# A change to a kernel

A Trainium2 kernel in Tile. Each change is traced through the code before it is run; then its result is given, and at the end why.

## The inputs

From the reference program:

~~~python
D_MODEL = 1024
BATCH = 1
SEQ = 512
DEPTH = 1
ATTN_HEADS = 8
ATTN_HEAD_DIM = 64
ATTN_V_DIM = 2 * ATTN_HEAD_DIM
Q_BLOCK = 128
NUM_BUCKETS = 32
MAX_DISTANCE = 128
SSM_EXPAND = 2
SSM_D_INNER = SSM_EXPAND * D_MODEL
SSM_HEAD_DIM = 64
SSM_HEADS = SSM_D_INNER // SSM_HEAD_DIM
SSM_GROUPS = 4
SSM_HEADS_PER_GROUP = SSM_HEADS // SSM_GROUPS
SSM_STATE = 128
SSM_CONV = 4
SSM_CHUNK = 128
D_FF = 2816
FFN_CONV = 3
RMS_EPS = 1e-6
SUBLN_EPS = 1e-5
Q_COLS = ATTN_HEADS * 2 * ATTN_HEAD_DIM
K_COLS = ATTN_HEADS * 2 * ATTN_HEAD_DIM
V_COLS = ATTN_HEADS * ATTN_V_DIM
Z_COLS = SSM_D_INNER
BC_COLS = SSM_GROUPS * SSM_STATE
XBC_COLS = SSM_D_INNER + 2 * BC_COLS
DT_COLS = SSM_HEADS
GATE_COLS = 2 * D_MODEL
IN_COLS = Q_COLS + K_COLS + V_COLS + Z_COLS + XBC_COLS + DT_COLS + GATE_COLS
kernel_name = "hybrid_diffattn_mamba2_gated_convffn"
~~~

The reference program's inputs, by name, type and shape:

~~~text
x: float32 [1, 512, 1024]
rel_bias: float32 [32, 8]
norm_mix_g: float32 [1, 1024]
w_in: float32 [1, 1024, 10272]
q_norm_g: float32 [1, 64]
k_norm_g: float32 [1, 64]
lambda_q1: float32 [1, 64]
lambda_k1: float32 [1, 64]
lambda_q2: float32 [1, 64]
lambda_k2: float32 [1, 64]
attn_subln_g: float32 [1, 128]
conv_ssm_w: float32 [1, 4, 3072]
conv_ssm_b: float32 [1, 3072]
dt_bias: float32 [1, 32]
a_log: float32 [1, 32]
d_skip: float32 [1, 32]
ssm_norm_g: float32 [1, 2048]
w_proj_attn: float32 [1, 1024, 1024]
w_proj_ssm: float32 [1, 2048, 1024]
w_out: float32 [1, 1024, 1024]
norm_ffn_g: float32 [1, 1024]
w_up: float32 [1, 1024, 5632]
conv_ffn_w: float32 [1, 3, 5632]
conv_ffn_b: float32 [1, 5632]
w_down: float32 [1, 2816, 1024]
~~~

## The kernel

This version passes the check below. Parts that the changes do not touch are left out, as marked.

~~~python
import math
from contextlib import ExitStack
import numpy as np
import concourse.bass as bass
import concourse.tile as tile
from concourse import mybir
from concourse._compat import with_exitstack
F32 = mybir.dt.float32
F32R = mybir.dt.float32r
I32 = mybir.dt.int32
AF = mybir.ActivationFunctionType
ALU = mybir.AluOpType
AX = mybir.AxisListType
PSUM = bass.MemoryType.PSUM
DRAM = bass.MemoryType.DRAM
P = 128
S = 512
D = 1024
NK = 8
NCH = 4
NG = 4
HPG = 8
NH = 8
DFF_T = 22
NEG = -1.0e30
LAM_INIT = 0.8 - 0.6 * math.exp(-0.3 * 0)
C_G1 = 0
C_CW = C_G1 + 8
C_CB = C_CW + 96
C_G2 = C_CB + 24
C_FW = C_G2 + 8
C_FB = C_FW + 132
C_SG = C_FB + 44
C_QG = C_SG + 1
C_KG = C_QG + 1
C_N = C_KG + 1
class Weights:
    def __init__(self, tc, ctx, ws, ahead):
        self.nc, self.tc, self.ws, self.ahead = tc.nc, tc, ws, ahead
        self.raw = ctx.enter_context(tc.tile_pool(name="wraw", bufs=3))
        self.parts = ctx.enter_context(tc.tile_pool(name="wparts", bufs=4))
        self.at = 0
    def next(self):
        nc = self.nc
        with self.tc.high_priority(offset=self.ahead):
            raw = self.raw.tile([P, 1024], F32, name="wr")
            nc.sync.dma_start(out=raw, in_=self.ws[self.at])
            hi = self.parts.tile([P, 1024], F32R, name="wh")
            nc.scalar.copy(out=hi, in_=raw)
            lo = self.parts.tile([P, 1024], F32R, name="wl")
            nc.vector.tensor_sub(out=lo, in0=raw, in1=hi.bitcast(F32))
        self.at += 1
        return hi, lo
@with_exitstack
def block_kernel(ctx, tc, xt, ws, cols, heads, lams, dskip, ssmg, relb, ident_d, ut_d, onehot_d, mline_d, out):
    nc = tc.nc
    V, A, G, T = nc.vector, nc.scalar, nc.gpsimd, nc.tensor
    const = ctx.enter_context(tc.tile_pool(name="const", bufs=1))
    small = ctx.enter_context(tc.tile_pool(name="small", bufs=4))
    dram = ctx.enter_context(tc.tile_pool(name="scratch", bufs=1, space=DRAM))
    mm = ctx.enter_context(tc.tile_pool(name="mm", bufs=3, space=PSUM))
    tpp = ctx.enter_context(tc.tile_pool(name="tpp", bufs=2, space=PSUM))
    sm_ctx = ExitStack()
    sm = sm_ctx.enter_context(tc.tile_pool(name="sm", bufs=3, space=PSUM, reuse_waits="tile"))
    def cst(name, shape, src):
        t = const.tile(shape, F32, name=name)
        nc.sync.dma_start(out=t, in_=src)
        return t
    def rsqrt(v, out_t, n, scale=None):
        it = small.tile([P, 16], I32, name="rsi")[:, :n]
        y = small.tile([P, 16], F32, name="rsy")[:, :n]
        t = small.tile([P, 16], F32, name="rst")[:, :n]
        V.tensor_scalar(out=it, in0=v.bitcast(I32), scalar1=1, scalar2=None, op0=ALU.logical_shift_right)
        V.tensor_scalar(out=y.bitcast(I32), in0=it, scalar1=-1, scalar2=0x5F3759DF, op0=ALU.mult, op1=ALU.add)
        for step in range(3):
            V.scalar_tensor_tensor(out=t, in0=y, scalar=-0.5, in1=y, op0=ALU.mult, op1=ALU.mult)
            V.tensor_mul(out=t, in0=t, in1=v)
            V.scalar_tensor_tensor(out=out_t if step == 2 else y, in0=t, scalar=1.5, in1=y, op0=ALU.add, op1=ALU.mult)
    ident = const.tile([P, P], F32, name="ident")
    ones = const.tile([P, P], F32, name="ones")
    pc = const.tile([P, C_N], F32, name="pc")
    W = Weights(tc, ctx, ws, 600)
    xg_ctx = ExitStack()
    xg_pool = xg_ctx.enter_context(tc.tile_pool(name="xg", bufs=1))
    xH = [xg_pool.tile([P, S], F32R, name=f"xH{k}") for k in range(NK)]
    xL = [xg_pool.tile([P, S], F32R, name=f"xL{k}") for k in range(NK)]
    nc.sync.dma_start(out=pc, in_=cols)
    V.memset(ones, 1.0)
    def row_scale(ssq, col, bc):
        ps = tpp.tile([P, S], F32, name="tp")
        for t in range(4):
            T.matmul(ps[:, t:t + 1], lhsT=ssq[:, t * P:(t + 1) * P], rhs=ones[:, 0:1], start=True, stop=True)
        v = small.tile([P, 4], F32, name="rsv")
        V.tensor_scalar(out=v, in0=ps[:, 0:4], scalar1=1.0 / D, scalar2=1e-6, op0=ALU.mult, op1=ALU.add)
        rsqrt(v, col, 4)
        pb = tpp.tile([P, S], F32, name="tp")
        for t in range(4):
            dg = small.tile([P, P], F32, name="diag")
            V.tensor_scalar(out=dg, in0=ident, scalar1=col[:, t:t + 1], scalar2=None, op0=ALU.mult)
            T.matmul(pb[:, t * P:(t + 1) * P], lhsT=ones, rhs=dg, start=True, stop=True)
        A.copy(out=bc, in_=pb)
    r_col = const.tile([P, 4], F32, name="r_col")
    rh_col = const.tile([P, 4], F32, name="rh_col")
    r_bc = const.tile([P, S], F32, name="r_bc")
    with tc.tile_pool(name="x0", bufs=1, side="right", reuse_waits="tile") as x0:
        ssq = x0.tile([P, S], F32, name="ssq")
        prev = None
        for k in range(NK):
            xk = x0.tile([P, S], F32, name=f"x{k}")
            nc.sync.dma_start(out=xk, in_=xt[:, k])
            if k == 1:
                nc.sync.dma_start(out=ident, in_=ident_d)
            A.activation(out=xH[k], in_=xk, func=AF.Identity, scale=pc[:, C_G1 + k:C_G1 + k + 1], bias=0.0)
            V.scalar_tensor_tensor(out=xL[k], in0=xk, scalar=pc[:, C_G1 + k:C_G1 + k + 1], in1=xH[k].bitcast(F32),
                                   op0=ALU.mult, op1=ALU.subtract)
            sq = x0.tile([P, S], F32, name="sq", bufs=3)
            A.activation(out=sq, in_=xk, func=AF.Square)
            if prev is None:
                prev = sq
            else:
                G.tensor_add(out=ssq, in0=prev, in1=sq)
                prev = ssq
        row_scale(ssq, r_col, r_bc)
    V.tensor_scalar(out=rh_col, in0=r_col, scalar1=0.5, scalar2=None, op0=ALU.mult)
    ut = cst("ut", [P, P], ut_d)
    hd = cst("hd", [32, 2], heads)
    dsk = cst("dsk", [P, 32], dskip.partition_broadcast(P))
    hw = const.tile([P, 120], F32, name="hw")
    V.tensor_scalar(out=hw, in0=pc[:, C_CW:C_CW + 120], scalar1=0.5, scalar2=None, op0=ALU.mult)
    def ctile(get, n, rH, rL):
        ps = mm.tile([P, S], F32, name="mm")
        for k in range(n):
            h, l = get(k)
            T.matmul(ps, lhsT=h, rhs=rH(k), start=(k == 0), stop=False)
            T.matmul(ps, lhsT=h, rhs=rL(k), start=False, stop=False)
            T.matmul(ps, lhsT=l, rhs=rH(k), start=False, stop=(k == n - 1))
        return ps
    def in_ctile():
        h, l = W.next()
        return ctile(lambda k: (h[:, k * P:(k + 1) * P], l[:, k * P:(k + 1) * P]), NK,
                     lambda k: xH[k], lambda k: xL[k])
    def in_block(done):
        u = [W.next() for _ in range(2)]
        for t in range(4):
            ps = mm.tile([P, S], F32, name="mm")[:, :256]
            for k in range(NK):
                h, l = (w[:, (k % 4) * 256:(k % 4 + 1) * 256] for w in u[k // 4])
                sl = slice(t * P, (t + 1) * P)
                T.matmul(ps, lhsT=xH[k][:, sl], rhs=h, start=(k == 0), stop=False)
                T.matmul(ps, lhsT=xH[k][:, sl], rhs=l, start=False, stop=False)
                T.matmul(ps, lhsT=xL[k][:, sl], rhs=h, start=False, stop=(k == NK - 1))
            done(t, ps)
    qcol = const.tile([P, 4, NCH, 32], F32, name="qcol")
    etot = const.tile([P, 32, NCH], F32, name="etot")
    cum_d = dram.tile([NG, NCH, HPG, P], F32, name="cum_d")
    etot_d = dram.tile([32, NCH], F32, name="etot_d")
    ps_dt = in_ctile()
    with tc.tile_pool(name="dtp", bufs=1, side="right", reuse_waits="tile") as dp:
        def rt(name):
            return dp.tile([32, S], F32, name=name)
        nega = dp.tile([32, 1], F32, name="nega")
        tmp, ab, e, u = rt("tmp"), rt("ab"), rt("e"), rt("u")
        dtr, adt, cum, ecum, dtw = rt("dtr"), rt("adt"), rt("cum"), rt("ecum"), rt("dtw")
        one_r = rt("one_r")
        G.memset(one_r, 1.0)
        V.tensor_mul(out=tmp, in0=ps_dt[0:32, :], in1=r_bc[0:32, :])
        A.activation(out=ab, in_=tmp, func=AF.Abs, bias=hd[:, 0:1], scale=1.0)
        A.activation(out=e, in_=ab, func=AF.Exp, scale=-1.0)
        V.tensor_scalar(out=u, in0=e, scalar1=1.0, scalar2=None, op0=ALU.add)
        A.activation(out=ab, in_=u, func=AF.Ln)
        V.scalar_tensor_tensor(out=u, in0=u, scalar=-1.0, in1=e, op0=ALU.add, op1=ALU.subtract)
        V.tensor_sub(out=ab, in0=ab, in1=u)
        V.tensor_scalar(out=tmp, in0=tmp, scalar1=hd[:, 0:1], scalar2=0.0, op0=ALU.add, op1=ALU.max)
        V.tensor_add(out=dtr, in0=tmp, in1=ab)
        A.activation(out=nega, in_=hd[:, 1:2], func=AF.Exp)
        V.tensor_scalar(out=adt, in0=dtr, scalar1=nega[:, 0:1], scalar2=-1.0, op0=ALU.mult, op1=ALU.mult)
        for c in range(NCH):
            sl = slice(c * P, (c + 1) * P)
            V.tensor_tensor_scan(out=cum[:, sl], data0=one_r[:, sl], data1=adt[:, sl], initial=0.0,
                                 op0=ALU.mult, op1=ALU.add)
        for g in range(NG):
            nc.sync.dma_start(out=cum_d[g].rearrange("c h l -> h c l"),
                              in_=cum[g * HPG:(g + 1) * HPG, :].rearrange("h (c l) -> h c l", c=NCH))
        A.activation(out=ecum, in_=cum, func=AF.Exp)
        for c in range(NCH):
            sl = slice(c * P, (c + 1) * P)
            A.activation(out=dtw[:, sl], in_=cum[:, sl], func=AF.Exp, scale=-1.0, bias=cum[:, c * P + P - 1:c * P + P])
        V.tensor_mul(out=dtw, in0=dtw, in1=dtr)
        nc.sync.dma_start(out=etot_d, in_=ecum.rearrange("h (c l) -> h c l", c=NCH)[:, :, P - 1])
        nc.sync.dma_start(out=etot, in_=etot_d.partition_broadcast(P))
        pq = sm.tile([P, S], F32, name="sm")
        for i, src in enumerate((dtr, cum, ecum, dtw)):
            for c in range(NCH):
                o = (i * NCH + c) * 32
                T.transpose(out=pq[:, o:o + 32], in_=src[:, c * P:(c + 1) * P], identity=ident[0:32, 0:32])
        A.copy(out=qcol.rearrange("p a c h -> p (a c h)"), in_=pq)
    c01 = const.tile([P, 2], F32, name="c01")
    gqk = const.tile([P, 1], F32, name="gqk")
    bias_d = dram.tile([P, NH, 256], F32, name="bias_d")
    line_d = dram.tile([NH, 384], F32, name="line_d")
    with tc.tile_pool(name="attb", bufs=1, side="right", reuse_waits="tile") as bp:
        rb = bp.tile([32, NH], F32, name="rb")
        nc.sync.dma_start(out=rb, in_=relb)
        rb31 = bp.tile([32, NH], F32, name="rb31")
        nc.sync.dma_start(out=rb31, in_=relb[31].partition_broadcast(32))
        oh = bp.tile([32, 384], F32, name="oh")
        nc.sync.dma_start(out=oh, in_=onehot_d)
        ml = bp.tile([NH, 384], F32, name="ml")
        nc.sync.dma_start(out=ml, in_=mline_d)
        V.tensor_sub(out=rb, in0=rb, in1=rb31)
        pl = sm.tile([P, S], F32, name="sm")
        T.matmul(pl[0:NH, 0:384], lhsT=rb, rhs=oh, start=True, stop=True)
        V.tensor_add(out=ml, in0=ml, in1=pl[0:NH, 0:384])
        nc.sync.dma_start(out=line_d, in_=ml)
        t0 = bp.tile([P, NH, 256], F32, name="t0")
        nc.sync.dma_start(out=t0, in_=bass.AP(tensor=line_d.tensor, offset=line_d.offset,
                                              ap=[[1, P], [384, NH], [1, 256]]))
        rev = bass.AP(tensor=t0.tensor, offset=t0.offset + 255, ap=[list(t0.ap[0]), [256, NH], [-1, 256]])
        tr = bp.tile([P, NH, 256], F32, name="tr")
        V.tensor_copy(out=tr, in_=rev)
        nc.sync.dma_start(out=bias_d, in_=tr)
        lm = bp.tile([P, 4, 64], F32, name="lm")
        nc.sync.dma_start(out=lm, in_=lams.partition_broadcast(P))
        lp = bp.tile([P, 2, 64], F32, name="lp")
        V.tensor_mul(out=lp, in0=lm[:, 0::2, :], in1=lm[:, 1::2, :])
        ls = bp.tile([P, 2], F32, name="ls")
        V.tensor_reduce(out=ls, in_=lp, axis=AX.X, op=ALU.add)
        A.activation(out=ls, in_=ls, func=AF.Exp)
        V.memset(c01[:, 0:1], 1.0)
        V.scalar_tensor_tensor(out=c01[:, 1:2], in0=ls[:, 1:2], scalar=-LAM_INIT, in1=ls[:, 0:1],
                               op0=ALU.add, op1=ALU.subtract)
        V.scalar_tensor_tensor(out=gqk, in0=pc[:, C_QG:C_QG + 1], scalar=0.125, in1=pc[:, C_KG:C_KG + 1],
                               op0=ALU.mult, op1=ALU.mult)
    mid_ctx = ExitStack()
    accp = mid_ctx.enter_context(tc.tile_pool(name="accp", bufs=1, side="right", reuse_waits="tile"))
    acc = [accp.tile([P, S], F32, name=f"acc{c}") for c in range(8)]
    ssd_ctx = ExitStack()
    sp = ssd_ctx.enter_context(tc.tile_pool(name="ssd", bufs=2, side="right", reuse_waits="tile"))
    def bch(colt, q, c, g):
        return colt[:, q, c, g * HPG:(g + 1) * HPG].unsqueeze(2).to_broadcast([P, HPG, 64])
    def conv_tile(ct, dst):
        ps = in_ctile()
        raw = sp.tile([P, S + 3], F32, name="raw")
        G.memset(raw[:, 0:3], 0.0)
        V.tensor_mul(out=raw[:, 3:], in0=ps, in1=r_bc)
        w = [hw[:, ct * 4 + j:ct * 4 + j + 1] for j in range(4)]
        A.activation(out=dst, in_=raw[:, 3:], func=AF.Identity, scale=w[3], bias=hw[:, 96 + ct:97 + ct])
        for j in (2, 1, 0):
            V.scalar_tensor_tensor(out=dst, in0=raw[:, j:j + S], scalar=w[j], in1=dst, op0=ALU.mult, op1=ALU.add)
        A.activation(out=raw[:, 0:S], in_=dst, func=AF.Tanh)
        V.scalar_tensor_tensor(out=dst, in0=raw[:, 0:S], scalar=1.0, in1=dst, op0=ALU.add, op1=ALU.mult)
    def ssd_in(g):
        st = {}
        todo = []
        def to_tokens(src, dst):
            tp = mm.tile([P, S], F32, name="mm")
            for c in range(NCH):
                T.transpose(out=tp[:, c * P:(c + 1) * P], in_=src[:, c * P:(c + 1) * P], identity=ident)
            for c in range(NCH):
                A.copy(out=dst(c), in_=tp[:, c * P:(c + 1) * P])
        def later(n):
            while len(todo) > n:
                to_tokens(*todo.pop(0))
        st["B"] = sp.tile([P, S], F32, name="Bc")
        conv_tile(16 + g, st["B"])
        st["C"] = sp.tile([P, S], F32, name="Cc")
        conv_tile(20 + g, st["C"])
        st["Bt"] = sp.tile([P, NCH, P], F32, name="Bt")
        todo.append((st["B"], lambda c: st["Bt"][:, c]))
        st["x"] = [sp.tile([P, S], F32, name="xtok", bufs=6) for _ in range(NCH)]
        for j in range(4):
            xc = sp.tile([P, S], F32, name="xc", bufs=3)
            conv_tile(4 * g + j, xc)
            later(1)
            todo.append((xc, lambda c, j=j: st["x"][c][:, j * P:(j + 1) * P]))
        st["z"] = [sp.tile([P, S], F32, name="sz", bufs=5) for _ in range(4)]
        for b in range(2):
            def done(t, ps):
                zs = st["z"][t][:, b * 256:(b + 1) * 256]
                zt = sp.tile([P, 256], F32, name="zt")
                A.activation(out=zs, in_=ps, func=AF.Copy, scale=rh_col[:, t:t + 1])
                A.activation(out=zt, in_=ps, func=AF.Tanh, scale=rh_col[:, t:t + 1])
                V.scalar_tensor_tensor(out=zs, in0=zt, scalar=1.0, in1=zs, op0=ALU.add, op1=ALU.mult)
                if b == 0 and t in (1, 3):
                    later(1 if t == 1 else 0)
            in_block(done)
        st["gb"] = sp.tile([P, S], F32, name="gb")
        nc.sync.dma_start(out=st["gb"], in_=ssmg[g].partition_broadcast(P))
        return st
    def ssd_core(g, st):
        yH = sp.tile([P, 4, S], F32R, name="yH", bufs=1)
        yL = sp.tile([P, 4, S], F32R, name="yL", bufs=1)
        h3 = lambda t: t.rearrange("p (h d) -> p h d", h=HPG)
        def pre(c):
            cs = slice(c * P, (c + 1) * P)
            xk = st["x"][c]
            dec = sp.tile([P, HPG, P], F32, name="dec", bufs=3)
            nc.sync.dma_start(out=dec, in_=cum_d[g, c].partition_broadcast(P))
            for h in range(HPG):
                V.tensor_scalar(out=dec[:, h], in0=dec[:, h], scalar1=qcol[:, 1, c, g * HPG + h:g * HPG + h + 1],
                                scalar2=0.0, op0=ALU.subtract, op1=ALU.min)
            A.activation(out=dec, in_=dec, func=AF.Exp)
            pcb = sm.tile([P, S], F32, name="sm")[:, :P]
            T.matmul(pcb, lhsT=st["B"][:, cs], rhs=st["C"][:, cs], start=True, stop=True)
            cb = sp.tile([P, P], F32, name="cb")
            V.tensor_mul(out=cb, in0=pcb, in1=ut)
            V.tensor_mul(out=dec, in0=dec, in1=cb.unsqueeze(1).to_broadcast([P, HPG, P]))
            xdt = sp.tile([P, S], F32, name="xdt")
            V.tensor_mul(out=h3(xdt), in0=h3(xk), in1=bch(qcol, 0, c, g))
            xw = None
            if c < NCH - 1:
                xw = sp.tile([P, S], F32, name="xw")
                G.tensor_mul(out=h3(xw), in0=h3(xk), in1=bch(qcol, 3, c, g))
            t1 = sp.tile([P, S], F32, name="t1")
            G.tensor_mul(out=h3(t1), in0=h3(xk),
                         in1=dsk[:, g * HPG:(g + 1) * HPG].unsqueeze(2).to_broadcast([P, HPG, 64]))
            return dec, xdt, xw, t1
        state = None
        nxt = pre(0)
        for c in range(NCH):
            cs = slice(c * P, (c + 1) * P)
            dec, xdt, xw, t1 = nxt
            if c > 0:
                yo = sm.tile([P, S], F32, name="sm")
                T.matmul(yo, lhsT=st["C"][:, cs], rhs=state, start=True, stop=True)
                t2 = sp.tile([P, S], F32, name="t2", bufs=1)
                V.tensor_mul(out=h3(t2), in0=h3(yo), in1=bch(qcol, 2, c, g))
                G.tensor_add(out=t1, in0=t1, in1=t2)
            if c < NCH - 1:
                pst = sm.tile([P, S], F32, name="sm")
                T.matmul(pst, lhsT=st["Bt"][:, c], rhs=xw, start=True, stop=True)
                ns = sp.tile([P, S], F32, name="state")
                if c == 0:
                    A.copy(out=ns, in_=pst)
                else:
                    G.tensor_mul(out=h3(ns), in0=h3(state),
                                 in1=etot[:, g * HPG:(g + 1) * HPG, c:c + 1].to_broadcast([P, HPG, 64]))
                    V.tensor_add(out=ns, in0=ns, in1=pst)
                state = ns
                nxt = pre(c + 1)
            yd = sm.tile([P, S], F32, name="sm")
            for h in range(HPG):
                T.matmul(yd[:, h * 64:(h + 1) * 64], lhsT=dec[:, h], rhs=xdt[:, h * 64:(h + 1) * 64],
                         start=True, stop=True)
            y = sp.tile([P, S], F32, name="y")
            V.tensor_add(out=y, in0=t1, in1=yd)
            V.tensor_mul(out=y, in0=y, in1=st["z"][c])
            ss = small.tile([P, 1], F32, name="ss")
            A.activation(out=t1, in_=y, func=AF.Square, accum_out=ss)
            v = small.tile([P, 1], F32, name="ssv")
            V.tensor_scalar(out=v, in0=ss, scalar1=1.0 / S, scalar2=1e-5, op0=ALU.mult, op1=ALU.add)
            rs = small.tile([P, 1], F32, name="ssr")
            rsqrt(v, rs, 1)
            V.scalar_tensor_tensor(out=y, in0=y, scalar=rs[:, 0:1], in1=st["gb"], op0=ALU.mult, op1=ALU.mult)
            tp = tpp.tile([P, S], F32, name="tp")
            for j in range(4):
                T.transpose(out=tp[:, j * P:(j + 1) * P], in_=y[:, j * P:(j + 1) * P], identity=ident)
            tp3 = tp.rearrange("p (j l) -> p j l", j=4)
            A.copy(out=yH[:, :, cs], in_=tp3)
            V.tensor_sub(out=yL[:, :, cs], in0=tp3, in1=yH[:, :, cs].bitcast(F32))
        return yH, yL
    def ssd_proj(g, yH, yL):
        for q in range(4):
            h, l = W.next()
            for i in range(2):
                c = 2 * q + i
                ps = ctile(lambda k: (h[:, (i * 4 + k) * P:(i * 4 + k + 1) * P], l[:, (i * 4 + k) * P:(i * 4 + k + 1) * P]),
                           4, lambda k: yH[:, k, :], lambda k: yL[:, k, :])
                if g == 0:
                    A.copy(out=acc[c], in_=ps)
                else:
                    V.tensor_add(out=acc[c], in0=acc[c], in1=ps)
    st = ssd_in(0)
    prev = None
    for g in range(NG):
        ys = ssd_core(g, st)
        if prev is not None:
            ssd_proj(g - 1, *prev)
        prev = ys
        if g + 1 < NG:
            st = ssd_in(g + 1)
    ssd_proj(NG - 1, *prev)
    ssd_ctx.close()
    ya_pool = mid_ctx.enter_context(tc.tile_pool(name="ya", bufs=1, side="right", reuse_waits="tile"))
    yaH = [ya_pool.tile([P, S], F32R, name=f"yaH{h}") for h in range(NH)]
    yaL = [ya_pool.tile([P, S], F32R, name=f"yaL{h}") for h in range(NH)]
    gp = mid_ctx.enter_context(tc.tile_pool(name="gt", bufs=1, side="right", reuse_waits="tile"))
    att_ctx = ExitStack()
    ap = att_ctx.enter_context(tc.tile_pool(name="att", bufs=2, side="right", reuse_waits="tile"))
    bias = ap.tile([P, NH, 256], F32, name="bias", bufs=1)
    nc.sync.dma_start(out=bias, in_=bias_d)
    def att_in():
        st = {}
        for nm in ("q", "k"):
            raw = ap.tile([P, 4, 4, 64], F32, name="qk", bufs=4)
            ss = ap.tile([P, 16], F32, name="qkss")
            def done(t, ps):
                A.copy(out=raw[:, t].rearrange("p a d -> p (a d)"), in_=ps)
                sq = ap.tile([P, 4, 64], F32, name="qksq")
                A.activation(out=sq.rearrange("p a d -> p (a d)"), in_=ps, func=AF.Square, scale=r_col[:, t:t + 1])
                V.tensor_reduce(out=ss[:, t * 4:(t + 1) * 4], in_=sq, axis=AX.X, op=ALU.add)
            in_block(done)
            v = small.tile([P, 16], F32, name="qkv")
            V.tensor_scalar(out=v, in0=ss, scalar1=1.0 / 64, scalar2=1e-6, op0=ALU.mult, op1=ALU.add)
            rr = small.tile([P, 16], F32, name="qkr")
            rsqrt(v, rr, 16)
            V.tensor_mul(out=rr.rearrange("p (t a) -> p t a", t=4), in0=rr.rearrange("p (t a) -> p t a", t=4),
                         in1=r_col.unsqueeze(2).to_broadcast([P, 4, 4]))
            V.tensor_mul(out=raw.rearrange("p t a d -> p (t a) d"), in0=raw.rearrange("p t a d -> p (t a) d"),
                         in1=rr.unsqueeze(2).to_broadcast([P, 16, 64]))
            st[nm] = raw
        vt = ap.tile([P, 4, 256], F32, name="vt")
        def done(t, ps):
            A.activation(out=vt[:, t], in_=ps, func=AF.Copy, scale=r_col[:, t:t + 1])
        in_block(done)
        st["v"] = vt
        return st
    pending = []
    def drain(n):
        while len(pending) > n:
            pending.pop(0)()
    def att_head(h, st):
# ... lines 423 to 425 left out
        for nm in ("q", "k"):
            tp = tpp.tile([P, S], F32, name="tp")
            for t in range(4):
                T.transpose(out=tp[:, t * P:(t + 1) * P],
                            in_=st[nm][:, t, 2 * hh:2 * hh + 2, :].rearrange("p a d -> p (a d)"), identity=ident)
            qk[nm] = ap.tile([P, S], F32, name=nm + "T")
            if nm == "q":
                A.copy(out=qk[nm], in_=tp)
            else:
                A.activation(out=qk[nm], in_=tp, func=AF.Copy, scale=gqk[:, 0:1])
        qT, kT = qk["q"], qk["k"]
        hold = {}
        def values(i, a):
            n = (i + 1) * P
            if i == 0:
                hold["po"] = pop.tile([P, S], F32, name="po")
            po = hold["po"]
            tp = tpp.tile([P, S], F32, name="tp")
            for b in range(i + 1):
                T.transpose(out=tp[:, b * P:(b + 1) * P], in_=a[:, b * P:(b + 1) * P], identity=ident)
            aT = ap.tile([P, S], F32, name="aT")
            A.copy(out=aT[:, :n], in_=tp[:, :n])
            for b in range(i + 1):
                T.matmul(po[:, i * P:(i + 1) * P], lhsT=aT[:, b * P:(b + 1) * P], rhs=vt[:, b, hh * P:(hh + 1) * P],
                         start=(b == 0), stop=(b == i))
            if i == 3:
                norm(po)
        def norm(po):
            o = ap.tile([P, 4, P], F32, name="o")
            sq = ap.tile([P, 4, P], F32, name="osq", bufs=1)
            A.activation(out=sq.rearrange("p a d -> p (a d)"), in_=po, func=AF.Square)
            v = small.tile([P, 4], F32, name="ov")
            V.tensor_reduce(out=v, in_=sq, axis=AX.X, op=ALU.add)
            V.tensor_scalar(out=v, in0=v, scalar1=1.0 / P, scalar2=1e-5, op0=ALU.mult, op1=ALU.add)
            rr = small.tile([P, 4], F32, name="orr")
            rsqrt(v, rr, 4)
            V.tensor_scalar(out=rr, in0=rr, scalar1=1.0 - LAM_INIT, scalar2=None, op0=ALU.mult)
            V.tensor_mul(out=o, in0=po.rearrange("p (a d) -> p a d", a=4), in1=rr.unsqueeze(2).to_broadcast([P, 4, P]))
            pending.append(lambda: finish(o))
        def finish(o):
            tp = tpp.tile([P, S], F32, name="tp")
            for t in range(4):
                T.transpose(out=tp[:, t * P:(t + 1) * P], in_=o[:, t], identity=ident)
            sg = pc[:, C_SG:C_SG + 1]
            A.activation(out=yaH[h], in_=tp, func=AF.Copy, scale=sg)
            V.scalar_tensor_tensor(out=yaL[h], in0=tp, scalar=sg, in1=yaH[h].bitcast(F32),
                                   op0=ALU.mult, op1=ALU.subtract)
        for i in range(4):
            n = (i + 1) * P
            nb = min(n, 256)
            pr, nm, ss = [], small.tile([P, 2], F32, name="nm"), small.tile([P, 2], F32, name="es")
            for m in range(2):
                lg = lgp.tile([P, S], F32, name="lg")
                T.matmul(lg[:, :n], lhsT=qT[m * 64:(m + 1) * 64, i * P:(i + 1) * P], rhs=kT[m * 64:(m + 1) * 64, :n],
                         start=True, stop=True)
                V.tensor_add(out=lg[:, n - nb:n], in0=lg[:, n - nb:n], in1=bias[:, h, 256 - nb:256])
                V.tensor_reduce(out=nm[:, m:m + 1], in_=lg[:, :n], axis=AX.X, op=ALU.max, negate=True)
                p_ = ap.tile([P, S], F32, name="p", bufs=5)
                A.activation(out=p_[:, :n], in_=lg[:, :n], func=AF.Exp, bias=nm[:, m:m + 1], accum_out=ss[:, m:m + 1])
                pr.append(p_)
            V.reciprocal(out=ss, in_=ss)
            V.tensor_mul(out=ss, in0=ss, in1=c01)
            V.tensor_scalar(out=pr[1][:, :n], in0=pr[1][:, :n], scalar1=ss[:, 1:2], scalar2=None, op0=ALU.mult)
            V.scalar_tensor_tensor(out=pr[0][:, :n], in0=pr[0][:, :n], scalar=ss[:, 0:1], in1=pr[1][:, :n],
                                   op0=ALU.mult, op1=ALU.add)
            drain(1)
            pending.append(lambda i=i, a=pr[0]: values(i, a))
    sm_ctx.close()
    ps_ctx = ExitStack()
    lgp = ps_ctx.enter_context(tc.tile_pool(name="lgp", bufs=2, space=PSUM, reuse_waits="tile"))
    pop = ps_ctx.enter_context(tc.tile_pool(name="pop", bufs=1, space=PSUM, reuse_waits="tile"))
    st = att_in()
# ... lines 498 to 501 left out
        st = nst
# ... lines 503 to 506 left out
    mp = mix_ctx.enter_context(tc.tile_pool(name="mixp", bufs=1, reuse_waits="tile"))
    mH = [mp.tile([P, S], F32R, name=f"mH{c}") for c in range(8)]
    mL = [mp.tile([P, S], F32R, name=f"mL{c}") for c in range(8)]
    if True:
        for c in range(8):
            ps = in_ctile()
            gt = gp.tile([P, S], F32, name="gt", bufs=2)
# ... lines 514 to 516 left out
        for c in range(8):
            ps = in_ctile()
            gt = gp.tile([P, S], F32, name="gt", bufs=2)
# ... lines 520 to 524 left out
            m = gp.tile([P, S], F32, name="m")
            V.scalar_tensor_tensor(out=m, in0=gt, scalar=1.0, in1=pa, op0=ALU.add, op1=ALU.mult)
            V.tensor_add(out=m, in0=m, in1=acc[c])
            A.activation(out=mH[c], in_=m, func=AF.Copy, scale=0.5)
            V.scalar_tensor_tensor(out=mL[c], in0=m, scalar=0.5, in1=mH[c].bitcast(F32),
                                   op0=ALU.mult, op1=ALU.subtract)
    mid_ctx.close()
    x1p = ctx.enter_context(tc.tile_pool(name="x1p", bufs=1, side="right", reuse_waits="tile"))
    x1 = [x1p.tile([P, S], F32, name=f"x1{c}") for c in range(8)]
    hH = [x1p.tile([P, S], F32R, name=f"hH{c}") for c in range(8)]
    hL = [x1p.tile([P, S], F32R, name=f"hL{c}") for c in range(8)]
    r2_col = const.tile([P, 4], F32, name="r2_col")
    r2_bc = const.tile([P, S], F32, name="r2_bc")
    with tc.tile_pool(name="wo", bufs=2, side="right", reuse_waits="tile") as op:
        ssq = op.tile([P, S], F32, name="ssq2", bufs=1)
        prev = None
        for c in range(8):
            h, l = W.next()
            ps = ctile(lambda k: (h[:, k * P:(k + 1) * P], l[:, k * P:(k + 1) * P]), NK,
                       lambda k: mH[k], lambda k: mL[k])
            xk = op.tile([P, S], F32, name="xr")
            nc.sync.dma_start(out=xk, in_=xt[:, c])
            V.tensor_add(out=x1[c], in0=xk, in1=ps)
            g2 = pc[:, C_G2 + c:C_G2 + c + 1]
            A.activation(out=hH[c], in_=x1[c], func=AF.Copy, scale=g2)
            V.scalar_tensor_tensor(out=hL[c], in0=x1[c], scalar=g2, in1=hH[c].bitcast(F32),
                                   op0=ALU.mult, op1=ALU.subtract)
            sq = op.tile([P, S], F32, name="sq2", bufs=3)
            A.activation(out=sq, in_=x1[c], func=AF.Square)
            if prev is None:
                prev = sq
            else:
                G.tensor_add(out=ssq, in0=prev, in1=sq)
                prev = ssq
        row_scale(ssq, r2_col, r2_bc)
    mix_ctx.close()
    xg_ctx.close()
    fp = ctx.enter_context(tc.tile_pool(name="ffa", bufs=1, reuse_waits="tile"))
    aH = [fp.tile([P, S], F32R, name=f"aH{i}") for i in range(DFF_T)]
    aL = [fp.tile([P, S], F32R, name=f"aL{i}") for i in range(DFF_T)]
    ft = ctx.enter_context(tc.tile_pool(name="fft", bufs=2, side="right", reuse_waits="tile"))
    def up_tile(ct, dst):
        h, l = W.next()
        ps = ctile(lambda k: (h[:, k * P:(k + 1) * P], l[:, k * P:(k + 1) * P]), NK, lambda k: hH[k], lambda k: hL[k])
        raw = ft.tile([P, S + 2], F32, name="uraw")
        G.memset(raw[:, 0:2], 0.0)
        V.tensor_mul(out=raw[:, 2:], in0=ps, in1=r2_bc)
        w = [pc[:, C_FW + ct * 3 + j:C_FW + ct * 3 + j + 1] for j in range(3)]
        A.activation(out=dst, in_=raw[:, 2:], func=AF.Identity, scale=w[2], bias=pc[:, C_FB + ct:C_FB + ct + 1])
        for j in (1, 0):
            V.scalar_tensor_tensor(out=dst, in0=raw[:, j:j + S], scalar=w[j], in1=dst, op0=ALU.mult, op1=ALU.add)
    for i in range(DFF_T):
        ug = ft.tile([P, S], F32, name="ug")
        up_tile(i, ug)
        A.activation(out=ug, in_=ug, func=AF.Silu)
        uv = ft.tile([P, S], F32, name="uv")
        up_tile(DFF_T + i, uv)
        V.tensor_mul(out=uv, in0=uv, in1=ug)
        A.copy(out=aH[i], in_=uv)
        V.tensor_sub(out=aL[i], in0=uv, in1=aH[i].bitcast(F32))
    units = {}
    for c in range(8):
        def get(k):
            b = c * DFF_T + k
            if b // 8 not in units:
                units[b // 8] = W.next()
            return tuple(w[:, (b % 8) * P:(b % 8 + 1) * P] for w in units[b // 8])
        ps = ctile(get, DFF_T, lambda k: aH[k], lambda k: aL[k])
        V.tensor_add(out=x1[c], in0=x1[c], in1=ps)
        nc.sync.dma_start(out=out[c], in_=x1[c])
def _buckets():
    n = np.arange(-127, 257)
    nf = np.maximum(n, 1).astype(np.float32)
    large = 16 + (np.log(nf / np.float32(16)) / np.float32(math.log(8.0)) * np.float32(16)).astype(np.int32)
    b = np.where(n < 16, np.maximum(n, 0), np.minimum(large, 31))
    onehot = ((np.arange(32)[:, None] == b[None, :]) & (n >= 0)[None, :]).astype(np.float32)
    mline = np.broadcast_to(np.where(n < 0, NEG, 0.0).astype(np.float32), (NH, 384))
    return onehot, np.ascontiguousarray(mline)
def kernel(x, rel_bias, norm_mix_g, w_in, q_norm_g, k_norm_g, lambda_q1, lambda_k1, lambda_q2, lambda_k2,
# ... lines 604 to 607 left out
    def ctiles(w):
        k, c = w.shape
        return w.reshape(k // P, P, c // P, P).transpose(2, 1, 0, 3)
    def chan(w):
        return ctiles(w).reshape(-1, P, 1024)
    def tok(w):
        return w.reshape(2, 4, P, -1, 256).transpose(3, 0, 2, 1, 4).reshape(-1, P, 1024)
# ... lines 615 to 626 left out
    pa, wo, up = chan(w_proj_attn), chan(w_out), chan(w_up)
    pssm = w_proj_ssm.reshape(4, 4, P, 4, 2, P).transpose(0, 3, 2, 4, 1, 5).reshape(4, 4, P, 1024)
    dn = ctiles(w_down).transpose(0, 2, 1, 3).reshape(22, 8, P, P).transpose(0, 2, 1, 3).reshape(22, P, 1024)
    def ssd_in(g):
        return [xbc[16 + g:17 + g], xbc[20 + g:21 + g], xbc[4 * g:4 * g + 4], z_[4 * g:4 * g + 4]]
# ... lines 632 to 648 left out
    def colsof(v):
        return v.reshape(-1, P).T
    cols = np.concatenate([
# ... lines 652 to 655 left out
        colsof(attn_subln_g), colsof(np.tile(q_norm_g, 2)), colsof(np.tile(k_norm_g, 2))], axis=1)
# ... lines 657 to 673 left out
    args = [nc.dram_tensor(n, a.shape, mybir.dt.from_np(a.dtype), kind="ExternalInput").ap() for n, a in arrays.items()]
    args.append(nc.dram_tensor("out_y", (8, P, S), F32, kind="ExternalOutput").ap())
# ... lines 676 to 681 left out
~~~

## The check

Each version is built for the chip and then run in the instruction-level simulator with its race detector on. The run must end, and the outputs must be finite and agree with the reference within bounds. A version can fail by a data race, a semaphore race, a deadlock, NaN or inf, wrong values, a read of memory that it has not written, or a refusal by the build. The simulator fills memory that was never written with NaN and refuses most reads of bytes that still belong to an earlier tile. Tile gives a tile its slot at its first write; tiles of one tag take their slots in the order in which the code first writes them, while other ready work may be reordered; a deadlock over slots is found when the kernel is built. The race detector takes semaphore waits and drains, with what follows from them, as order. Queue order serves between TensorE's matmuls and transposes, except in the row-tile case below; on another engine it does not order a compute instruction's write after an earlier compute instruction's read, whatever the distance. It also counts as data races, when nothing orders them, two engines on one PSUM bank and 32-partition quadrant, reads included; two matmuls from different row tiles of one tiling mode into one bank and quadrant; and two Pool instructions in which different Q7 cores both read or both write the same 16 partitions, the cores being counted from each operand's start partition. A wait on an engine's compute instruction covers its earlier compute instructions. Most reads of SBUF or PSUM bytes last written under another tensor's name are refused, padding included.

## Change 1, to the kernel above

~~~diff
--- before.py
+++ after.py
@@ -86,41 +86,44 @@
     xL = [xg_pool.tile([P, S], F32R, name=f"xL{k}") for k in range(NK)]
     nc.sync.dma_start(out=pc, in_=cols)
     V.memset(ones, 1.0)
-    def row_scale(ssq, col, bc):
-        ps = tpp.tile([P, S], F32, name="tp")
+    def row_scale(sqs, n, col, bc, pool, alt):
+        ps = [(alt if t < 2 else tpp).tile([P, S], F32, name="sm" if t < 2 else "tp") for t in range(4)]
+        for k, sq in enumerate(sqs):
+            for t in range(4):
+                T.matmul(ps[t][:, 0:1], lhsT=sq[:, t * P:(t + 1) * P], rhs=ones[:, 0:1], start=(k == 0), stop=(k == n - 1))
+        v = small.tile([P, 4], F32, name="rsv")
         for t in range(4):
-            T.matmul(ps[:, t:t + 1], lhsT=ssq[:, t * P:(t + 1) * P], rhs=ones[:, 0:1], start=True, stop=True)
-        v = small.tile([P, 4], F32, name="rsv")
-        V.tensor_scalar(out=v, in0=ps[:, 0:4], scalar1=1.0 / D, scalar2=1e-6, op0=ALU.mult, op1=ALU.add)
+            V.tensor_scalar(out=v[:, t:t + 1], in0=ps[t][:, 0:1], scalar1=1.0 / D, scalar2=1e-6, op0=ALU.mult, op1=ALU.add)
         rsqrt(v, col, 4)
         pb = tpp.tile([P, S], F32, name="tp")
+        dg = pool.tile([P, 4, P], F32, name="diag")
         for t in range(4):
-            dg = small.tile([P, P], F32, name="diag")
-            V.tensor_scalar(out=dg, in0=ident, scalar1=col[:, t:t + 1], scalar2=None, op0=ALU.mult)
-            T.matmul(pb[:, t * P:(t + 1) * P], lhsT=ones, rhs=dg, start=True, stop=True)
+            V.tensor_scalar(out=dg[:, t], in0=ident, scalar1=col[:, t:t + 1], scalar2=None, op0=ALU.mult)
+            T.matmul(pb[:, t * P:(t + 1) * P], lhsT=ones, rhs=dg[:, t], start=True, stop=True)
         A.copy(out=bc, in_=pb)
     r_col = const.tile([P, 4], F32, name="r_col")
     rh_col = const.tile([P, 4], F32, name="rh_col")
     r_bc = const.tile([P, S], F32, name="r_bc")
+    mid_ctx = ExitStack()
     with tc.tile_pool(name="x0", bufs=1, side="right", reuse_waits="tile") as x0:
-        ssq = x0.tile([P, S], F32, name="ssq")
-        prev = None
-        for k in range(NK):
-            xk = x0.tile([P, S], F32, name=f"x{k}")
-            nc.sync.dma_start(out=xk, in_=xt[:, k])
-            if k == 1:
-                nc.sync.dma_start(out=ident, in_=ident_d)
-            A.activation(out=xH[k], in_=xk, func=AF.Identity, scale=pc[:, C_G1 + k:C_G1 + k + 1], bias=0.0)
-            V.scalar_tensor_tensor(out=xL[k], in0=xk, scalar=pc[:, C_G1 + k:C_G1 + k + 1], in1=xH[k].bitcast(F32),
-                                   op0=ALU.mult, op1=ALU.subtract)
-            sq = x0.tile([P, S], F32, name="sq", bufs=3)
-            A.activation(out=sq, in_=xk, func=AF.Square)
-            if prev is None:
-                prev = sq
-            else:
-                G.tensor_add(out=ssq, in0=prev, in1=sq)
-                prev = ssq
-        row_scale(ssq, r_col, r_bc)
+        with tc.high_priority(offset=100000):
+            xa = [x0.tile([P, 2, S], F32, name=f"x{k}") for k in range(NK // 2)]
+            for k in range(NK // 2):
+                nc.sync.dma_start(out=xa[k], in_=xt[:, 2 * k:2 * k + 2])
+            nc.sync.dma_start(out=ident, in_=ident_d)
+        def squares():
+            for k in range(NK):
+                xk = xa[k // 2][:, k % 2]
+                g1 = pc[:, C_G1 + k:C_G1 + k + 1]
+                A.activation(out=xH[k], in_=xk, func=AF.Identity, scale=g1, bias=0.0)
+                V.scalar_tensor_tensor(out=xL[k], in0=xk, scalar=g1, in1=xH[k].bitcast(F32), op0=ALU.mult, op1=ALU.subtract)
+                sq = x0.tile([P, S], F32, name="sq", bufs=4)
+                if k % 2 == 0:
+                    G.tensor_mul(out=sq, in0=xk, in1=xk)
+                else:
+                    A.activation(out=sq, in_=xk, func=AF.Square)
+                yield sq
+        row_scale(squares(), NK, r_col, r_bc, x0, sm)
     V.tensor_scalar(out=rh_col, in0=r_col, scalar1=0.5, scalar2=None, op0=ALU.mult)
     ut = cst("ut", [P, P], ut_d)
     hd = cst("hd", [32, 2], heads)
@@ -154,29 +157,28 @@
     etot = const.tile([P, 32, NCH], F32, name="etot")
     cum_d = dram.tile([NG, NCH, HPG, P], F32, name="cum_d")
     etot_d = dram.tile([32, NCH], F32, name="etot_d")
+    line_d = dram.tile([NH, 384], F32, name="line_d")
     ps_dt = in_ctile()
     with tc.tile_pool(name="dtp", bufs=1, side="right", reuse_waits="tile") as dp:
         def rt(name):
             return dp.tile([32, S], F32, name=name)
         nega = dp.tile([32, 1], F32, name="nega")
-        tmp, ab, e, u = rt("tmp"), rt("ab"), rt("e"), rt("u")
-        dtr, adt, cum, ecum, dtw = rt("dtr"), rt("adt"), rt("cum"), rt("ecum"), rt("dtw")
-        one_r = rt("one_r")
-        G.memset(one_r, 1.0)
+        tmp, ab, e, u, dtr, cum, ecum = (rt(n) for n in ("tmp", "ab", "e", "u", "dtr", "cum", "ecum"))
         V.tensor_mul(out=tmp, in0=ps_dt[0:32, :], in1=r_bc[0:32, :])
         A.activation(out=ab, in_=tmp, func=AF.Abs, bias=hd[:, 0:1], scale=1.0)
         A.activation(out=e, in_=ab, func=AF.Exp, scale=-1.0)
         V.tensor_scalar(out=u, in0=e, scalar1=1.0, scalar2=None, op0=ALU.add)
         A.activation(out=ab, in_=u, func=AF.Ln)
         V.scalar_tensor_tensor(out=u, in0=u, scalar=-1.0, in1=e, op0=ALU.add, op1=ALU.subtract)
-        V.tensor_sub(out=ab, in0=ab, in1=u)
         V.tensor_scalar(out=tmp, in0=tmp, scalar1=hd[:, 0:1], scalar2=0.0, op0=ALU.add, op1=ALU.max)
+        V.tensor_sub(out=tmp, in0=tmp, in1=u)
         V.tensor_add(out=dtr, in0=tmp, in1=ab)
         A.activation(out=nega, in_=hd[:, 1:2], func=AF.Exp)
+        adt, dtw = e, ab
         V.tensor_scalar(out=adt, in0=dtr, scalar1=nega[:, 0:1], scalar2=-1.0, op0=ALU.mult, op1=ALU.mult)
         for c in range(NCH):
             sl = slice(c * P, (c + 1) * P)
-            V.tensor_tensor_scan(out=cum[:, sl], data0=one_r[:, sl], data1=adt[:, sl], initial=0.0,
+            V.tensor_tensor_scan(out=cum[:, sl], data0=ones[0:32, :], data1=adt[:, sl], initial=0.0,
                                  op0=ALU.mult, op1=ALU.add)
         for g in range(NG):
             nc.sync.dma_start(out=cum_d[g].rearrange("c h l -> h c l"),
@@ -194,36 +196,28 @@
                 o = (i * NCH + c) * 32
                 T.transpose(out=pq[:, o:o + 32], in_=src[:, c * P:(c + 1) * P], identity=ident[0:32, 0:32])
         A.copy(out=qcol.rearrange("p a c h -> p (a c h)"), in_=pq)
+    accp = mid_ctx.enter_context(tc.tile_pool(name="accp", bufs=1, side="right", reuse_waits="tile"))
+    acc = [accp.tile([P, S], F32, name=f"acc{c}") for c in range(8)]
     c01 = const.tile([P, 2], F32, name="c01")
     gqk = const.tile([P, 1], F32, name="gqk")
-    bias_d = dram.tile([P, NH, 256], F32, name="bias_d")
-    line_d = dram.tile([NH, 384], F32, name="line_d")
-    with tc.tile_pool(name="attb", bufs=1, side="right", reuse_waits="tile") as bp:
-        rb = bp.tile([32, NH], F32, name="rb")
-        nc.sync.dma_start(out=rb, in_=relb)
-        rb31 = bp.tile([32, NH], F32, name="rb31")
-        nc.sync.dma_start(out=rb31, in_=relb[31].partition_broadcast(32))
-        oh = bp.tile([32, 384], F32, name="oh")
+    def att_consts(bp):
+        rb = bp.tile([32, 2 * NH], F32, name="xc", bufs=3)
+        nc.sync.dma_start(out=rb[:, :NH], in_=relb)
+        nc.sync.dma_start(out=rb[:, NH:], in_=relb[31].partition_broadcast(32))
+        oh = bp.tile([32, 384], F32, name="xdt")
         nc.sync.dma_start(out=oh, in_=onehot_d)
-        ml = bp.tile([NH, 384], F32, name="ml")
+        ml = bp.tile([NH, 384], F32, name="xw")
         nc.sync.dma_start(out=ml, in_=mline_d)
-        V.tensor_sub(out=rb, in0=rb, in1=rb31)
+        V.tensor_sub(out=rb[:, :NH], in0=rb[:, :NH], in1=rb[:, NH:])
         pl = sm.tile([P, S], F32, name="sm")
-        T.matmul(pl[0:NH, 0:384], lhsT=rb, rhs=oh, start=True, stop=True)
+        T.matmul(pl[0:NH, 0:384], lhsT=rb[:, :NH], rhs=oh, start=True, stop=True)
         V.tensor_add(out=ml, in0=ml, in1=pl[0:NH, 0:384])
         nc.sync.dma_start(out=line_d, in_=ml)
-        t0 = bp.tile([P, NH, 256], F32, name="t0")
-        nc.sync.dma_start(out=t0, in_=bass.AP(tensor=line_d.tensor, offset=line_d.offset,
-                                              ap=[[1, P], [384, NH], [1, 256]]))
-        rev = bass.AP(tensor=t0.tensor, offset=t0.offset + 255, ap=[list(t0.ap[0]), [256, NH], [-1, 256]])
-        tr = bp.tile([P, NH, 256], F32, name="tr")
-        V.tensor_copy(out=tr, in_=rev)
-        nc.sync.dma_start(out=bias_d, in_=tr)
-        lm = bp.tile([P, 4, 64], F32, name="lm")
+        lm = bp.tile([P, 4, 64], F32, name="t1")
         nc.sync.dma_start(out=lm, in_=lams.partition_broadcast(P))
-        lp = bp.tile([P, 2, 64], F32, name="lp")
+        lp = bp.tile([P, 2, 64], F32, name="y")
         V.tensor_mul(out=lp, in0=lm[:, 0::2, :], in1=lm[:, 1::2, :])
-        ls = bp.tile([P, 2], F32, name="ls")
+        ls = small.tile([P, 2], F32, name="ls")
         V.tensor_reduce(out=ls, in_=lp, axis=AX.X, op=ALU.add)
         A.activation(out=ls, in_=ls, func=AF.Exp)
         V.memset(c01[:, 0:1], 1.0)
@@ -231,9 +225,6 @@
                                op0=ALU.add, op1=ALU.subtract)
         V.scalar_tensor_tensor(out=gqk, in0=pc[:, C_QG:C_QG + 1], scalar=0.125, in1=pc[:, C_KG:C_KG + 1],
                                op0=ALU.mult, op1=ALU.mult)
-    mid_ctx = ExitStack()
-    accp = mid_ctx.enter_context(tc.tile_pool(name="accp", bufs=1, side="right", reuse_waits="tile"))
-    acc = [accp.tile([P, S], F32, name=f"acc{c}") for c in range(8)]
     ssd_ctx = ExitStack()
     sp = ssd_ctx.enter_context(tc.tile_pool(name="ssd", bufs=2, side="right", reuse_waits="tile"))
     def bch(colt, q, c, g):
@@ -297,9 +288,9 @@
             dec = sp.tile([P, HPG, P], F32, name="dec", bufs=3)
             nc.sync.dma_start(out=dec, in_=cum_d[g, c].partition_broadcast(P))
             for h in range(HPG):
-                V.tensor_scalar(out=dec[:, h], in0=dec[:, h], scalar1=qcol[:, 1, c, g * HPG + h:g * HPG + h + 1],
-                                scalar2=0.0, op0=ALU.subtract, op1=ALU.min)
-            A.activation(out=dec, in_=dec, func=AF.Exp)
+                A.activation(out=dec[:, h], in_=dec[:, h], func=AF.Relu, scale=-1.0,
+                             bias=qcol[:, 1, c, g * HPG + h:g * HPG + h + 1])
+            A.activation(out=dec, in_=dec, func=AF.Exp, scale=-1.0)
             pcb = sm.tile([P, S], F32, name="sm")[:, :P]
             T.matmul(pcb, lhsT=st["B"][:, cs], rhs=st["C"][:, cs], start=True, stop=True)
             cb = sp.tile([P, P], F32, name="cb")
@@ -344,7 +335,7 @@
                          start=True, stop=True)
             y = sp.tile([P, S], F32, name="y")
             V.tensor_add(out=y, in0=t1, in1=yd)
-            V.tensor_mul(out=y, in0=y, in1=st["z"][c])
+            G.tensor_mul(out=y, in0=y, in1=st["z"][c])
             ss = small.tile([P, 1], F32, name="ss")
             A.activation(out=t1, in_=y, func=AF.Square, accum_out=ss)
             v = small.tile([P, 1], F32, name="ssv")
@@ -379,6 +370,7 @@
         prev = ys
         if g + 1 < NG:
             st = ssd_in(g + 1)
+    att_consts(sp)
     ssd_proj(NG - 1, *prev)
     ssd_ctx.close()
     ya_pool = mid_ctx.enter_context(tc.tile_pool(name="ya", bufs=1, side="right", reuse_waits="tile"))
@@ -387,8 +379,6 @@
     gp = mid_ctx.enter_context(tc.tile_pool(name="gt", bufs=1, side="right", reuse_waits="tile"))
     att_ctx = ExitStack()
     ap = att_ctx.enter_context(tc.tile_pool(name="att", bufs=2, side="right", reuse_waits="tile"))
-    bias = ap.tile([P, NH, 256], F32, name="bias", bufs=1)
-    nc.sync.dma_start(out=bias, in_=bias_d)
     def att_in():
         st = {}
         for nm in ("q", "k"):
@@ -435,6 +425,10 @@
                 A.activation(out=qk[nm], in_=tp, func=AF.Copy, scale=gqk[:, 0:1])
         qT, kT = qk["q"], qk["k"]
         hold = {}
+        b0 = ap.tile([P, 256], F32, name="b0")
+        nc.sync.dma_start(out=b0, in_=bass.AP(tensor=line_d.tensor, offset=line_d.offset + 384 * h, ap=[[1, P], [1, 256]]))
+        bias = ap.tile([P, 256], F32, name="bias")
+        G.tensor_copy(out=bias, in_=bass.AP(tensor=b0.tensor, offset=b0.offset + 255, ap=[list(b0.ap[0]), [-1, 256]]))
         def values(i, a):
             n = (i + 1) * P
             if i == 0:
@@ -478,7 +472,7 @@
                 lg = lgp.tile([P, S], F32, name="lg")
                 T.matmul(lg[:, :n], lhsT=qT[m * 64:(m + 1) * 64, i * P:(i + 1) * P], rhs=kT[m * 64:(m + 1) * 64, :n],
                          start=True, stop=True)
-                V.tensor_add(out=lg[:, n - nb:n], in0=lg[:, n - nb:n], in1=bias[:, h, 256 - nb:256])
+                V.tensor_add(out=lg[:, n - nb:n], in0=lg[:, n - nb:n], in1=bias[:, 256 - nb:256])
                 V.tensor_reduce(out=nm[:, m:m + 1], in_=lg[:, :n], axis=AX.X, op=ALU.max, negate=True)
                 p_ = ap.tile([P, S], F32, name="p", bufs=5)
                 A.activation(out=p_[:, :n], in_=lg[:, :n], func=AF.Exp, bias=nm[:, m:m + 1], accum_out=ss[:, m:m + 1])
@@ -535,28 +529,23 @@
     hL = [x1p.tile([P, S], F32R, name=f"hL{c}") for c in range(8)]
     r2_col = const.tile([P, 4], F32, name="r2_col")
     r2_bc = const.tile([P, S], F32, name="r2_bc")
-    with tc.tile_pool(name="wo", bufs=2, side="right", reuse_waits="tile") as op:
-        ssq = op.tile([P, S], F32, name="ssq2", bufs=1)
-        prev = None
-        for c in range(8):
-            h, l = W.next()
-            ps = ctile(lambda k: (h[:, k * P:(k + 1) * P], l[:, k * P:(k + 1) * P]), NK,
-                       lambda k: mH[k], lambda k: mL[k])
-            xk = op.tile([P, S], F32, name="xr")
-            nc.sync.dma_start(out=xk, in_=xt[:, c])
-            V.tensor_add(out=x1[c], in0=xk, in1=ps)
-            g2 = pc[:, C_G2 + c:C_G2 + c + 1]
-            A.activation(out=hH[c], in_=x1[c], func=AF.Copy, scale=g2)
-            V.scalar_tensor_tensor(out=hL[c], in0=x1[c], scalar=g2, in1=hH[c].bitcast(F32),
-                                   op0=ALU.mult, op1=ALU.subtract)
-            sq = op.tile([P, S], F32, name="sq2", bufs=3)
-            A.activation(out=sq, in_=x1[c], func=AF.Square)
-            if prev is None:
-                prev = sq
-            else:
-                G.tensor_add(out=ssq, in0=prev, in1=sq)
-                prev = ssq
-        row_scale(ssq, r2_col, r2_bc)
+    with tc.tile_pool(name="rsp", bufs=2, space=PSUM, reuse_waits="tile") as rsp, tc.tile_pool(name="wo", bufs=2, side="right", reuse_waits="tile") as op:
+        def squares():
+            for c in range(8):
+                h, l = W.next()
+                ps = ctile(lambda k: (h[:, k * P:(k + 1) * P], l[:, k * P:(k + 1) * P]), NK,
+                           lambda k: mH[k], lambda k: mL[k])
+                xk = op.tile([P, S], F32, name="xr")
+                nc.sync.dma_start(out=xk, in_=xt[:, c])
+                V.tensor_add(out=x1[c], in0=xk, in1=ps)
+                g2 = pc[:, C_G2 + c:C_G2 + c + 1]
+                A.activation(out=hH[c], in_=x1[c], func=AF.Copy, scale=g2)
+                V.scalar_tensor_tensor(out=hL[c], in0=x1[c], scalar=g2, in1=hH[c].bitcast(F32),
+                                       op0=ALU.mult, op1=ALU.subtract)
+                sq = op.tile([P, S], F32, name="sq2", bufs=3)
+                A.activation(out=sq, in_=x1[c], func=AF.Square)
+                yield sq
+        row_scale(squares(), 8, r2_col, r2_bc, op, rsp)
     mix_ctx.close()
     xg_ctx.close()
     fp = ctx.enter_context(tc.tile_pool(name="ffa", bufs=1, reuse_waits="tile"))
~~~

### Trace

1. The hunks, in order.
- `row_scale` takes a generator, four PSUM accumulators (two `alt` tiles tagged "sm", two `tpp`), and one `diag` tile [P,4,P].
- `x0` loads four `xa` tiles of [P,2,S] at high priority, then `ident`; squares alternate between Pool and ScalarE (`sq`, bufs=4).
- `line_d` is declared earlier.
- The dt block drops `one_r`, aliases `adt, dtw = e, ab`, reorders the softplus correction, and scans against `ones[0:32, :]`.
- `accp` opens before `ssd`. The `attb` block becomes `att_consts`, on `sp` tags xc, xdt, xw, t1, y.
- `dec` uses Relu then Exp on ScalarE; `y*z` moves to Pool.
- `att_consts(sp)` runs after the group loop.
- `bias_d` goes; each head loads `b0` and reverses it on Pool into `bias` [P,256].
- The output projection becomes a generator with a new PSUM pool `rsp`, bufs=2.

2. Do the four open accumulation groups clear each other? At k=0 each `ps[t][:, 0:1]` is written with start=True, at k=1..6 with neither flag, at k=7 with stop=True. The PSUM page of the Trainium skill states that `first_mm` clears the 2 KiB bank of its output. Each [P,S] fp32 tile is 512×4 = 2048 bytes, one bank, and the four are distinct live tiles. Under the second call the `ctile` groups between them use `mm` banks. No group shares a bank, so the sums hold. Element m of ps[t] is the sum over p and k of sq[p, 128t+m], the same quantity as before; n is 8 in both calls.

3. Slots in `row_scale`. The tp tag has two slots: ps[2], ps[3], then `pb`. `pb` needs the slot of ps[2], released by the `V.tensor_scalar` that writes `v[:, 2:3]`. That read depends only on the matmuls of ps[2], which do not wait for `pb`. The "sm" tag has three slots in the first call and takes two; `rsp` has two. Nothing else writes a tp tile between the first matmul and `pb`. No cycle.

4. Square tiles. Tile k=4 takes the slot of k=0, whose four matmuls precede it in code and need nothing later. With `sq2` bufs=3, c=3 waits for the matmuls of c=0. The generator yields each tile before the next is made. The Pool square reads and writes SBUF only. `xa[k // 2][:, k % 2]` for k=0, 5, 7 gives tile 0 half 0, tile 2 half 1, tile 3 half 1, matching `xt[:, 2k:2k+2]`. All eight halves are written by the DMAs under those names.

5. Could the priority 100000 starve or cycle? The five DMAs write tiles of free slots and wait on nothing. `pc` and the weights follow on the queue; their data edges remain.

6. `diag`: VectorE writes `dg[:, t]`, TensorE reads it, and the next VectorE write goes to another 512-byte slice. `ident` is loaded before its first reader. Fine.

7. PSUM space for `rsp`. mm 3 + tpp 2 + lgp 2 + pop 1 = 8 banks. If `ps_ctx` were open, two more would not fit. Its close is not among the printed lines; `att_ctx.close()` and the creation of `mix_ctx` are also absent, and all belong to the omitted lines 503 to 506. That is partly left out, so the verdict does not rest on it. With `ps_ctx` closed, 3+2+2 = 7 banks.

8. The dt block. Earlier: dtr = max(tmp+b,0) + (ln(u) − corr). Now: (max − corr) + ln(u). Only rounding differs. Is `e` dead when `adt` overwrites it? Its last reader is the `in1=e` instruction, earlier in code, and Tile adds the write-after-read edge. `ab` is last read by `V.tensor_add(out=dtr, ...)` before the Exp writes it as `dtw`. `ones[0:32, :]` is [32,128], matching `adt[:, sl]`, and the memset wrote it. The scan gives the same cumulative sums.

9. `dec`. First pass: relu(−cum_l + cum_s) = max(cum_s − cum_l, 0). Then exp of its negative = exp(min(cum_l − cum_s, 0)). Same as before, never above 1, so no inf. The bias operand `qcol[:, 1, c, ...]` is [P,1], legal on ScalarE.

10. Pool `y` multiply: t1 + yd was put into SBUF `y` by VectorE, so no PSUM operand reaches Pool. Pool operands start at partition 0, so each core keeps its own 16 partitions.

11. `att_consts(sp)`. At that point all four `ssd_core` calls are written. `rb` takes an xc slot after group 3's transposes. `oh`, `ml`, `lm`, `lp` take xdt, xw, t1, y slots whose users have all been written and await nothing here. `ssd_proj(3)` uses yH and yL, other tags. Are all bytes read written? `rb[:, :NH]` and `rb[:, NH:]` by two DMAs; `oh`, `ml` and `lm` whole; `lp` by the multiply; `ls` by the reduce. The matmul reads K=32 rows and 8 columns, and VectorE reads `pl[0:NH, 0:384]`, exactly what was written. `sm` is still open. The tag shapes are at most the existing 2048 bytes, so `sp` does not grow.

12. Row tiles: the K=32 matmul enters a bank used earlier by 128-row matmuls. The slot was released by a VectorE or ScalarE read that waited for those matmuls, so they have completed. Not a conflict.

13. Are `c01` and `gqk` ready? They are written in `att_consts` before `att_head` is traced. `line_d` is written in whole by the DMA from `ml`; the reads carry the tensor `line_d.tensor`, so the edge is recorded.

14. `b0` indices: offset 384h + p + j. Maximum for h=7: 2688+127+255 = 3070, below 3072. Reversed: bias[p,j] = line[h, p+255−j], equal to the former `tr[p,h,j]`. The hand-built source runs from element 255 down to 0 of a 256-wide row, in bounds. `b0` is fully written by its DMA. For i=0, nb=128, `bias[:, 128:256]`; for i≥1 the whole row. Head h+2 reuses a slot after head h's adds, all earlier in code. A negative step on Pool: the Trainium skill's SBUF page measures a backward step on VectorE only, and does not say for Pool; the operand stays a start plus step/count pairs. A small doubt remains.

15. SBUF. x0: 16+8+2 = 26 KiB against 24, with 2 KiB of `diag` gone from `small`. Projection phase: W 44, xg 32, mixp 32, x1p 48, wo 4+6+4 = 14, const and small about 14 KiB: about 184 of roughly 208. Attention shrinks by 4 KiB. The right-side order stays nested: x0 and dtp close before accp opens.

16. Weighing. No printed line yields a fault. The riskiest new access is the per-head read of `line_d` through a hand-built pattern and its reversal on Pool, closed by `offset=line_d.offset + 384 * h` staying within 3072 elements and by the tracked tensor names. Remaining doubts are the unseen `ps_ctx` close and the backward Pool read. The forecast is that the version passes.

Verdict before the run: it passes the check (chance of passing: 83 in 100).

### Result

The version passed the check.

## Why change 1 passed

A near version produced NaN or inf:

~~~text
NonfiniteError: dt.float32@dec_896_set+256:[[1024, 128], [1, 128]]_acted has 3841 nonfinite elements, 23.443603515625%
~~~

From that version to this one:

~~~diff
--- before.py
+++ after.py
@@ -155,5 +155,4 @@
             done(t, ps)
     qcol = const.tile([P, 4, NCH, 32], F32, name="qcol")
-    ncum = const.tile([P, NCH, 32], F32, name="ncum")
     etot = const.tile([P, 32, NCH], F32, name="etot")
     cum_d = dram.tile([NG, NCH, HPG, P], F32, name="cum_d")
@@ -198,5 +197,4 @@
                 T.transpose(out=pq[:, o:o + 32], in_=src[:, c * P:(c + 1) * P], identity=ident[0:32, 0:32])
         A.copy(out=qcol.rearrange("p a c h -> p (a c h)"), in_=pq)
-        V.tensor_scalar(out=ncum, in0=qcol[:, 1], scalar1=-1.0, scalar2=None, op0=ALU.mult)
     accp = mid_ctx.enter_context(tc.tile_pool(name="accp", bufs=1, side="right", reuse_waits="tile"))
     acc = [accp.tile([P, S], F32, name=f"acc{c}") for c in range(8)]
@@ -291,11 +289,12 @@
             nc.sync.dma_start(out=dec, in_=cum_d[g, c].partition_broadcast(P))
             for h in range(HPG):
-                A.activation(out=dec[:, h], in_=dec[:, h], func=AF.Exp, bias=ncum[:, c, g * HPG + h:g * HPG + h + 1])
+                A.activation(out=dec[:, h], in_=dec[:, h], func=AF.Relu, scale=-1.0,
+                             bias=qcol[:, 1, c, g * HPG + h:g * HPG + h + 1])
+            A.activation(out=dec, in_=dec, func=AF.Exp, scale=-1.0)
             pcb = sm.tile([P, S], F32, name="sm")[:, :P]
             T.matmul(pcb, lhsT=st["B"][:, cs], rhs=st["C"][:, cs], start=True, stop=True)
             cb = sp.tile([P, P], F32, name="cb")
             V.tensor_mul(out=cb, in0=pcb, in1=ut)
-            V.scalar_tensor_tensor(out=dec, in0=dec, scalar=1.0, in1=cb.unsqueeze(1).to_broadcast([P, HPG, P]),
-                                   op0=ALU.min, op1=ALU.mult)
+            V.tensor_mul(out=dec, in0=dec, in1=cb.unsqueeze(1).to_broadcast([P, HPG, P]))
             xdt = sp.tile([P, S], F32, name="xdt")
             V.tensor_mul(out=h3(xdt), in0=h3(xk), in1=bch(qcol, 0, c, g))
~~~

The riskiest place is the decay factor. Partition s and column l of `dec` need exp(cum_l − cum_s). The scan sums `adt`, a product with `-1.0` of positive factors, so `cum` falls along a chunk and the exponent is positive wherever l < s. `ut` removes those entries, but only after the Exp.

The near version ran `func=AF.Exp, bias=ncum[...]` on the bare difference and clamped later, with `op0=ALU.min` against 1.0. Large differences overflowed fp32 in the Exp output. The message names a ScalarE result inside `dec`, `[[1024, 128], [1, 128]]`: 128 × 128 = 16384 elements, and 3841 of them is 23.44 %. Strictly l < s covers 8128 elements, enough to hold all of these. The offset 256 is likely head index 2, since each head takes 128 elements.

The passing lines compute Relu(cum_s − cum_l) with `scale=-1.0`, then `func=AF.Exp, scale=-1.0`. The exponent is at most 0 and the result at most 1. In the near version, a later minimum of inf and 1.0 would give 1. The deciding rule comes from the message: a nonfinite ScalarE result fails, even if a later instruction would remove it. Its effect on a chip was not run.

The trace in hindsight. The forecast was right. Step 9 decided it: it derives exp(min(cum_l − cum_s, 0)), "never above 1, so no inf", which is exactly what the near version lacked at its Exp. The recounted numbers hold: 26 KiB against 24 in `x0`, a total of 184 KiB, and 3070 below 3072. Step 7 rested on left-out lines for the close of `ps_ctx`; the pass settles that the build found PSUM room for `rsp`. Step 14 left the backward Pool read open; the pass settles it for the build and simulator only, and on a chip it is not run.

To carry over. When a clamp around an exponential is moved or moved to another engine, check that it still bounds the exponent before the Exp, including entries that a later mask or minimum discards, because this check rejects a nonfinite result of the Exp.
